# A change to a kernel

A Trainium2 kernel in raw Bass for eight cores. Each change is traced through the code before it is run; then its result is given, and at the end why.

## The inputs

From the reference program:

~~~python
D_MODEL = 1024
BATCH = 8
SEQ = 4096
DEPTH = 1
PLE_DIM = 256
D_FF = 2816
D_MIX = D_MODEL
CHUNK = 128
GM_HEADS = 4
GM_HEAD_DIM = 128
GM_WIDTH = GM_HEADS * GM_HEAD_DIM
SB_HEADS = 8
SB_HEAD_DIM = 64
SB_WIDTH = SB_HEADS * SB_HEAD_DIM
SB_BLOCK = 128
MIX_IN_WIDTH = 2 * GM_WIDTH + 3 * SB_WIDTH
EPS = 1e-6
kernel_name = "hybrid_gmlp_stickbreaking_macaron_block"
def setup_inputs(seed: int = 0) -> dict:
    key = jax.random.key(seed)
    ks = jax.random.split(key, 18)
    f32 = jnp.float32
    def nrm(k, shape, fan_in):
        return jax.random.normal(k, shape, f32) * (fan_in ** -0.5)
    def gain(k, shape):
        return jnp.ones(shape, f32) + 0.05 * jax.random.normal(k, shape, f32)
    return {
        "x": jax.random.normal(ks[0], (BATCH, SEQ, D_MODEL), f32),
        "p": jax.random.normal(ks[1], (DEPTH, BATCH, SEQ, PLE_DIM), f32),
        "ffn1_norm": gain(ks[2], (DEPTH, D_MODEL)),
        "ffn1_w_in": nrm(ks[3], (DEPTH, D_MODEL, 2 * D_FF), D_MODEL),
        "ffn1_w_out": nrm(ks[4], (DEPTH, D_FF, D_MODEL), D_FF),
        "mix_norm": gain(ks[5], (DEPTH, D_MODEL)),
        "w_mix_in": nrm(ks[6], (DEPTH, D_MODEL, MIX_IN_WIDTH), D_MODEL),
        "gmlp_v_norm": gain(ks[7], (DEPTH, GM_WIDTH)),
        "gmlp_w_s": nrm(ks[8], (DEPTH, GM_HEADS, CHUNK, CHUNK), CHUNK),
        "gmlp_b": jnp.ones((DEPTH, GM_HEADS, CHUNK), f32) + 0.1 * jax.random.normal(ks[9], (DEPTH, GM_HEADS, CHUNK), f32),
        "w_mix_out": nrm(ks[10], (DEPTH, D_MIX, D_MODEL), D_MIX),
        "ffn2_norm": gain(ks[11], (DEPTH, D_MODEL)),
        "ffn2_w_in": nrm(ks[12], (DEPTH, D_MODEL, 2 * D_FF), D_MODEL),
        "ffn2_w_out": nrm(ks[13], (DEPTH, D_FF, D_MODEL), D_FF),
        "ple_norm": gain(ks[14], (DEPTH, D_MODEL)),
        "ple_w_gate": nrm(ks[15], (DEPTH, D_MODEL, D_MODEL), D_MODEL),
        "ple_w_proj": nrm(ks[16], (DEPTH, PLE_DIM, D_MODEL), PLE_DIM),
        "final_norm": gain(ks[17], (D_MODEL,)),
    }
~~~

## The kernel

This version passes the check below. Parts that the changes do not touch are left out, as marked.

~~~python
import numpy as np
import concourse.bass as bass
import concourse.mybir as mybir
from concourse.bass_utils import run_bass_kernel_spmd
F32 = mybir.dt.float32
BF16 = mybir.dt.bfloat16
AF = mybir.ActivationFunctionType
ALU = mybir.AluOpType
D = 1024
DFF = 2816
NFF = DFF // 128
T = 512
EPS = 1e-6
RING = 12
NF = 3
NP = 4
NA = 3
NKV = 3
DELAY = 1
EARLY = 0.94
ENGS = ("pe", "act", "dve", "pool", "sp")
class Res:
    __slots__ = ("name", "w", "r")
    def __init__(self, name):
        self.name = name
        self.w = None
        self.r = {}
class Op:
    __slots__ = ("eng", "seq", "fn", "waits", "needed", "dma", "val")
class Sched:
    def __init__(self):
        self.q = {e: [] for e in ENGS}
        self.ncomp = {e: 0 for e in ENGS}
        self.obs = {e: {} for e in ENGS}
        self.dma_cnt = {}
    def op(self, eng, fn, reads=(), writes=(), dma=None, extra=()):
        o = Op()
        o.eng = eng
        o.fn = fn
        o.dma = dma
        o.needed = False
        o.val = 0
        waits = {}
        obs = self.obs[eng]
        def need(p):
            if p.dma is None:
                key = p.eng
                if p.eng == eng and eng == "pe" and dma is None:
                    return
            else:
                key = "dma:" + p.dma
            if obs.get(key, 0) >= p.seq:
                return
            cur = waits.get(key)
            if cur is None or cur.seq < p.seq:
                waits[key] = p
        for r in reads:
            if r.w is not None:
                need(r.w)
        for w in writes:
            if w.w is not None:
                need(w.w)
            for p in w.r.values():
                need(p)
        for p in extra:
            need(p)
        for key, p in waits.items():
            obs[key] = p.seq
            p.needed = True
        o.waits = list(waits.values())
        if dma is None:
            self.ncomp[eng] += 1
            o.seq = self.ncomp[eng]
            key = eng
        else:
            self.dma_cnt[dma] = self.dma_cnt.get(dma, 0) + 1
            o.seq = self.dma_cnt[dma]
            key = "dma:" + dma
        for r in reads:
            cur = r.r.get(key)
            if cur is None or cur.seq < o.seq:
                r.r[key] = o
        for w in writes:
            w.w = o
            w.r = {}
        self.q[eng].append(o)
        return o
    def emit(self, nc, block):
        sems = {e: nc.alloc_semaphore("s_" + e) for e in ENGS}
        dsems = {c: nc.alloc_semaphore("d_" + c) for c in self.dma_cnt}
# ... lines 91 to 115 left out
class Buf:
    __slots__ = ("ap", "res", "chan")
    def __init__(self, ap, res, chan=None):
        self.ap = ap
        self.res = res if isinstance(res, list) else [res]
        self.chan = chan
def f_mm(out, lhsT, rhs, start, stop, skip=False):
    if skip:
        return lambda e: e.matmul(out, lhsT, rhs, start=start, stop=stop, skip_group_check=True)
    return lambda e: e.matmul(out, lhsT, rhs, start=start, stop=stop)
def f_act(out, in_, func, bias=None, scale=None, accum_out=None):
    kw = {}
    if bias is not None:
        kw["bias"] = bias
    if scale is not None:
        kw["scale"] = scale
    if accum_out is not None:
        kw["accum_out"] = accum_out
    return lambda e: e.activation(out, in_, func, **kw)
def f_copy(out, in_):
    return lambda e: e.tensor_copy(out, in_)
def f_acopy(out, in_):
    return lambda e: e.activation(out, in_, AF.Copy)
def f_tt(out, in0, in1, op):
    return lambda e: e.tensor_tensor(out, in0, in1, op)
def f_ts(out, in0, s1, s2, op0, op1=None):
    if op1 is None:
        return lambda e: e.tensor_scalar(out, in0, s1, None, op0)
    return lambda e: e.tensor_scalar(out, in0, s1, s2, op0, op1)
def f_stt(out, in0, scalar, in1, op0, op1):
    return lambda e: e.scalar_tensor_tensor(out, in0, scalar, in1, op0, op1)
def f_scan(out, in0, in1, init, op0, op1):
    return lambda e: e.tensor_tensor_scan(out, in0, in1, init, op0, op1)
def f_dmat(out, in_):
    return lambda e: e.dma_start_transpose(out=out, in_=in_)
def f_memset(ap, v):
    return lambda e: e.memset(ap, v)
def f_dma(out, in_):
    return lambda e: e.dma_start(out=out, in_=in_)
def tile_unit_order():
# ... lines 156 to 168 left out
    for oc in range(4):
# ... lines 170 to 172 left out
    for qc in range(4):
        order.append(("mi_q", qc))
    for kc in range(4):
# ... lines 176 to 185 left out
    return order
def unit_cols(u):
    if u[0] == "out":
        return (min(u[3] * 8 + 8, NFF) - u[3] * 8) * 128
    return 1024
def build(NT, interleave_on=True):
    nc = bass.Bass("TRN2", target_bir_lowering=False)
    S_TOK = NT * T
    def din(name, shape):
        return nc.dram_tensor(name, shape, F32, kind="ExternalInput").ap()
    order = tile_unit_order()
    NU = len(order)
# ... lines 198 to 200 left out
    wpk_d = din("wpk", [NU, 128, 1024])
# ... lines 202 to 205 left out
    outT_d = nc.dram_tensor("outT", [D, S_TOK], F32, kind="ExternalOutput").ap()
    uidx = {u: i for i, u in enumerate(order)}
    wscr = nc.dram_tensor("wscr", [NU, 128, 1024], BF16).ap()
    hscr = nc.dram_tensor("hscr", [NT, D, T], F32).ap()
    kvscr = nc.dram_tensor("kvscr", [NT, 128, 4096], BF16).ap()
    off = [(nc.sbuf_base + 63) // 64 * 64]
    top = nc.sbuf_top
    def salloc(name, shape, dtype, at=None):
        esz = 4 if dtype == F32 else 2
        n = 1
        for s in shape[1:]:
            n *= s
        nbytes = n * esz
        if at is None:
            o = off[0]
            off[0] += (nbytes + 63) // 64 * 64
            assert off[0] <= top, "SBUF overflow %d > %d" % (off[0], top)
        else:
            o = at
        return nc.alloc_sbuf_tensor_at(name, shape, dtype, offset=o), o
    scanm, _ = salloc("scanm", [128, 640], BF16)
    ones_bf, _ = salloc("ones_bf", [128, 128], BF16)
    ones_bf = ones_bf[:, :]
    g32, _ = salloc("g32", [128, 40], F32)
    gvg, _ = salloc("gvg", [128, 512], F32)
    bbc, _ = salloc("bbc", [128, 4, 128], F32)
    wsT, _ = salloc("wsT", [128, 4, 128], BF16)
    ssq, _ = salloc("ssq", [128, 4], F32)
    rs1, _ = salloc("rs1", [128, 4], F32)
    junk, _ = salloc("junk", [128, 4], F32)
    biasc, _ = salloc("biasc", [128, 4], F32)
    kvcur, _ = salloc("kvcur", [128, 4, 1024], BF16)
    kvb = [salloc("kvb%d" % i, [128, 1024], BF16)[0] for i in range(NKV)]
    qT, _ = salloc("qT", [128, 4, T], BF16)
    hTb = [salloc("hT%d" % i, [128, 8, T], F32)[0] for i in range(3)]
    xnT, _ = salloc("xnT", [128, 8, T], BF16)
    mixedT, _ = salloc("mixedT", [128, 8, T], BF16)
    pT, _ = salloc("pT", [128, 2, T], BF16)
    hid, scr_off = salloc("hid", [128, NFF, T], BF16)
    efb = [salloc("ef%d" % i, [128, T], F32)[0] for i in range(2)]
    sqb = [salloc("sq%d" % i, [128, T], BF16)[0] for i in range(8)]
    rrb = [salloc("rr%d" % i, [128, T], F32)[0] for i in range(2)]
    stp = [salloc("stp%d" % i, [128, T], F32)[0] for i in range(2)]
    ring = [salloc("ring%d" % i, [128, 1024], BF16)[0] for i in range(RING)]
    Pb = [salloc("P%d" % i, [128, 2, T + 1], F32)[0] for i in range(NP)]
    Ab = [salloc("A%d" % i, [128, 2, T], BF16)[0] for i in range(NA)]
    ATb = [salloc("AT%d" % i, [128, 8, T], BF16)[0] for i in range(2)]
    fst_t = [salloc("fst%d" % i, [128, 1024], F32)[0] for i in range(NF)]
    cst = salloc("cst", [128, 768], F32, at=scr_off)[0]
    wsm = salloc("wsm", [128, 4, 128], F32, at=scr_off + 4096)[0]
    scr_res = [Res("scr%d" % i) for i in range(NFF)]
    guT = salloc("guT", [128, 4, T], BF16, at=scr_off)[0]
    guT_res = [scr_res[i] for i in range(4)]
    gvn = salloc("gvn", [128, 4, T], BF16, at=scr_off + 4096)[0]
    gvn_res = [scr_res[4 + i] for i in range(4)]
    print("SBUF used %d of %d" % (off[0], top))
    zp = [nc.alloc_psum_tensor("zp%d" % i, [128, 1024], F32) for i in range(2)]
    hbank = [nc.alloc_psum_tensor("bank%d" % i, [128, 512], F32) for i in range(4, 8)]
    banks = [zp[0][:, 0:512], zp[0][:, 512:1024], zp[1][:, 0:512], zp[1][:, 512:1024]] + [b[:, :] for b in hbank]
    bank_res = [Res("bank%d" % i) for i in range(8)]
    R_const = Res("const")
    R_g = Res("g32")
    hT_resb = [[Res("hT%d_%d" % (i, k)) for k in range(8)] for i in range(3)]
    xnT_res = [Res("xnT%d" % k) for k in range(8)]
    mixedT_res = [Res("mixedT%d" % k) for k in range(8)]
    qT_res = [Res("qT%d" % k) for k in range(4)]
    kvcur_res = [Res("kvcur%d" % k) for k in range(4)]
    kvb_res = [Res("kvb%d" % k) for k in range(NKV)]
    kvscr_res = [Res("kvscr%d" % t) for t in range(NT)]
    hscr_res = [[Res("hscr%d_%d" % (t, g)) for g in range(4)] for t in range(NT)]
    P_res = [Res("P%d" % i) for i in range(NP)]
    A_res = [Res("A%d" % i) for i in range(NA)]
    AT_res = [[Res("AT%d_%d" % (i, b)) for b in range(4)] for i in range(2)]
    pT_res = [Res("pT%d" % k) for k in range(2)]
    ef_res = [Res("ef%d" % i) for i in range(2)]
    gvt = efb[0]
    gvt_res = ef_res[0]
    sq_res = [Res("sq%d" % i) for i in range(8)]
    rr_res = [Res("rr%d" % i) for i in range(2)]
    stp_res = [Res("stp%d" % i) for i in range(2)]
    ring_res = [Res("ring%d" % i) for i in range(RING)]
    ssq_res = Res("ssq")
    rs1_res = Res("rs1")
    junk_res = Res("junk")
    misc_res = Res("misc")
    wscr_res = [Res("wscr%d" % i) for i in range(NU)]
    fst = [(fst_t[i], [Res("fst%d" % i)]) for i in range(NF)]
    cast_eng = ("dve", "pool", "act")
    class DrySched:
        def op(self, *a, **k):
            return None
    class DryRing:
        def __init__(self):
            self.stream = []
        def get(self, u):
            self.stream.append(u)
            return Buf(ring[0], ring_res[0])
        def prime(self):
            pass
    counts = {}
    def program(S, rg, dry):
        class BankPool:
            def __init__(self, ids):
                self.ids = ids
                self.i = 0
            def next(self):
                b = self.ids[self.i % len(self.ids)]
                self.i += 1
                return Buf(banks[b], bank_res[b])
        allbanks = BankPool(list(range(8)))
        pools = {}
        pools["side"] = BankPool([5, 6, 7])
        evac_i = [0]
        mode = {"inter": False}
        def evac_eng():
            evac_i[0] += 1
            if mode["inter"]:
                return "dve"
            return "act" if evac_i[0] % 2 else "dve"
        def emit_copy(eng, out, in_, reads, writes):
            if eng == "act":
                S.op("act", f_acopy(out, in_), reads=reads, writes=writes)
            else:
                S.op(eng, f_copy(out, in_), reads=reads, writes=writes)
        S.op("sp", f_dma(cst[:, :], cst_d[:, :]), writes=scr_res[0:4], dma="c0")
        S.op("sp", f_dma(g32[:, :], norms_d[:, :]), writes=[R_g], dma="c1")
        S.op("sp", f_dma(gvg[:, :], gvn_d.partition_broadcast(128)), writes=[misc_res], dma="c2")
        S.op("sp", f_dma(bbc[:, :, :].rearrange("p h t -> p (h t)"), gb_d.partition_broadcast(128)), writes=[misc_res], dma="c3")
        S.op("sp", f_dma(wsm[:, :, :], gws_d[:, :, :]), writes=scr_res[4:6], dma="c4")
        rg.prime()
        S.op("dve", f_memset(ones_bf, 1.0), writes=[R_const])
        S.op("dve", f_memset(biasc[:, 0:1], 1024.0 * EPS), writes=[R_const])
        S.op("dve", f_memset(biasc[:, 1:2], 512.0 * EPS), writes=[R_const])
        S.op("dve", f_memset(biasc[:, 2:4], 1.0), writes=[R_const])
        S.op("dve", f_copy(scanm[:, :], cst[:, 128:768]), reads=scr_res[0:4], writes=[R_const])
        S.op("dve", f_ts(g32[:, :], g32[:, :], 32.0, None, ALU.mult), reads=[R_g], writes=[R_g])
        S.op("dve", f_ts(gvg[:, :], gvg[:, :], float(np.sqrt(512.0)), None, ALU.mult), reads=[misc_res], writes=[misc_res])
        for h in range(4):
            S.op("dve", f_tt(wsT[:, h, :], wsm[:, h, :], cst[:, 0:128], ALU.mult), reads=scr_res[0:6], writes=[misc_res])
        rr_i = [0]
        def square(hb, k):
            S.op("act", f_act(sqb[k][:, :], hTb[hb][:, k, :], AF.Square), reads=[hT_resb[hb][k]], writes=[sq_res[k]])
        def warm_ln():
            S.op("act", f_act(junk[:, 0:1], biasc[:, 2:3], AF.Ln), reads=[R_const], writes=[junk_res])
        def norm_scale(bp):
            ssb = bp.next()
            r = rr_i[0] % 2
            rr_i[0] += 1
            for k in range(8):
                S.op("pe", f_mm(ssb.ap, ones_bf, sqb[k][:, :], k == 0, k == 7), reads=[sq_res[k], R_const], writes=ssb.res)
            S.op("act", f_act(rrb[r][:, :], ssb.ap, AF.Ln, bias=biasc[:, 0:1]), reads=ssb.res + [R_const], writes=[rr_res[r]])
            S.op("act", f_act(rrb[r][:, :], rrb[r][:, :], AF.Exp, scale=-0.5), reads=[rr_res[r]], writes=[rr_res[r]])
            return r
        def norm_apply(ni, hb, k, r, out, out_res):
            S.op("dve", f_stt(out, hTb[hb][:, k, :], g32[:, ni * 8 + k:ni * 8 + k + 1], rrb[r][:, :], ALU.mult, ALU.mult),
                 reads=[hT_resb[hb][k], rr_res[r], R_g], writes=[out_res])
        def norm(ni, hb, bp, r=None):
            if r is None:
                r = norm_scale(bp)
            for k in range(8):
                norm_apply(ni, hb, k, r, xnT[:, k, :], xnT_res[k])
        def proj_group(us, src, src_res, bp):
            ws = [rg.get(u) for u in us]
            bks = [bp.next() for _ in us]
# ... lines 370 to 375 left out
        def step_pending():
            if pending:
                try:
                    next(pending[0])
                except StopIteration:
                    pending.pop(0)
        def proj8(w, src, src_res, bank):
            for k in range(8):
                S.op("pe", f_mm(bank.ap, w.ap[:, k * 128:(k + 1) * 128], src[:, k, :], k == 0, k == 7),
                     reads=w.res + [src_res[k]], writes=bank.res)
        def ffn_gen(fi, ni, hb, bp, r=None):
            hT = hTb[hb]
            hT_res = hT_resb[hb]
            norm(ni, hb, bp, r)
            yield
            first = proj_group([("in", fi, 0, 0), ("in", fi, 0, 1), ("in", fi, 1, 0)], xnT, xnT_res, bp)
            yield
            for c in range(NFF):
                if c == 0:
                    bg, bu = first[0], first[1]
                else:
                    if c == 1:
                        bg = first[2]
                    else:
                        wg = rg.get(("in", fi, c, 0))
                        bg = bp.next()
                        proj8(wg, xnT, xnT_res, bg)
                        yield
                    wu = rg.get(("in", fi, c, 1))
                    bu = bp.next()
                    proj8(wu, xnT, xnT_res, bu)
                i = c % 2
                ef = efb[i][:, :]
                er = [ef_res[i]]
                S.op("act", f_act(ef, bg.ap, AF.Sigmoid), reads=bg.res, writes=er)
                S.op("dve", f_tt(ef, ef, bg.ap, ALU.mult), reads=er + bg.res, writes=er)
                S.op("dve", f_tt(hid[:, c, :], ef, bu.ap, ALU.mult), reads=er + bu.res, writes=[scr_res[c]])
                step_pending()
                yield
            while pending:
                step_pending()
            for j in range(8):
                by = bp.next()
                for piece in range(3):
                    w = rg.get(("out", fi, j, piece))
                    c0 = piece * 8
                    c1 = min(c0 + 8, NFF)
                    for c in range(c0, c1):
                        ci = c - c0
                        S.op("pe", f_mm(by.ap, w.ap[:, ci * 128:(ci + 1) * 128], hid[:, c, :], c == 0, c == NFF - 1),
                             reads=w.res + [scr_res[c]], writes=by.res)
                    if piece < 2:
                        yield
                S.op("dve", f_stt(hT[:, j, :], by.ap, 0.5, hT[:, j, :], ALU.mult, ALU.add), reads=by.res + [hT_res[j]], writes=[hT_res[j]])
                if j == 7:
                    warm_ln()
                square(hb, j)
                if j < 7:
                    yield
        def load_x(ti):
            hb = ti % 2
            for g in range(4):
                S.op("sp", f_dma(hTb[hb][:, 2 * g:2 * g + 2, :],
                                 xT_d[g * 256:(g + 1) * 256, ti * T:(ti + 1) * T].rearrange("(k p) t -> p k t", p=128)),
                     writes=[hT_resb[hb][2 * g], hT_resb[hb][2 * g + 1]], dma="x%d" % g)
        def h_pieces(ti, g):
            return hscr[ti, g * 256:(g + 1) * 256, :].rearrange("(k p) t -> p k t", p=128)
        def spill_h(ti):
            hb = ti % 2
            for g in range(4):
                S.op("sp", f_dma(h_pieces(ti, g), hTb[hb][:, 2 * g:2 * g + 2, :]),
                     reads=[hT_resb[hb][2 * g], hT_resb[hb][2 * g + 1]], writes=[hscr_res[ti][g]], dma="hs%d" % g)
        def load_h(ti, hb):
            for g in range(4):
                S.op("sp", f_dma(hTb[hb][:, 2 * g:2 * g + 2, :], h_pieces(ti, g)), reads=[hscr_res[ti][g]],
                     writes=[hT_resb[hb][2 * g], hT_resb[hb][2 * g + 1]], dma="hl%d" % g)
        def front_gen(ti, bp, r=None):
            for _ in ffn_gen(0, 0, ti % 2, bp, r):
                yield
            norm(1, ti % 2, bp)
            yield
        def run(gen):
            n = 0
            for _ in gen:
                n += 1
            return n
        def mix_front(ti, nxt):
            hb = ti % 2
            bp = allbanks
            for oc in range(4):
                w = rg.get(("mi_u", oc))
                bk = bp.next()
                proj8(w, xnT, xnT_res, bk)
                S.op("act", f_act(guT[:, oc, :], bk.ap, AF.Gelu), reads=bk.res, writes=[guT_res[oc]])
            wv = [rg.get(("mi_gv", kp)) for kp in range(4)]
            for tb in range(4):
                bk = bp.next()
                for k in range(8):
                    w = wv[k // 2]
                    S.op("pe", f_mm(bk.ap, xnT[:, k, tb * 128:(tb + 1) * 128], w.ap[:, (k % 2) * 512:(k % 2 + 1) * 512], k == 0, k == 7),
                         reads=w.res + [xnT_res[k]], writes=bk.res)
                S.op("act", f_act(gvn[:, tb, :], bk.ap, AF.Gelu), reads=bk.res, writes=[gvn_res[tb]])
                S.op("act", f_act(efb[1][:, :], gvn[:, tb, :], AF.Square, accum_out=ssq[:, tb:tb + 1]),
                     reads=[gvn_res[tb]], writes=[ef_res[1], ssq_res])
            S.op("act", f_act(rs1[:, 0:4], ssq[:, 0:4], AF.Ln, bias=biasc[:, 1:2]), reads=[ssq_res, R_const], writes=[rs1_res])
            S.op("act", f_act(rs1[:, 0:4], rs1[:, 0:4], AF.Exp, scale=-0.5), reads=[rs1_res], writes=[rs1_res])
            for tb in range(4):
                S.op("dve", f_stt(gvn[:, tb, :], gvn[:, tb, :], rs1[:, tb:tb + 1], gvg[:, :], ALU.mult, ALU.mult),
                     reads=[gvn_res[tb], rs1_res, misc_res], writes=[gvn_res[tb]])
            for qc in range(4):
                w = rg.get(("mi_q", qc))
                bk = bp.next()
                proj8(w, xnT, xnT_res, bk)
                if qc % 2:
                    S.op("act", f_act(qT[:, qc, :], bk.ap, AF.Copy, scale=0.125), reads=bk.res, writes=[qT_res[qc]])
                else:
                    S.op("dve", f_ts(qT[:, qc, :], bk.ap, 0.125, None, ALU.mult), reads=bk.res, writes=[qT_res[qc]])
            for kc in range(4):
                w = rg.get(("mi_k", kc))
                bk = bp.next()
                proj8(w, xnT, xnT_res, bk)
                emit_copy(evac_eng(), kvcur[:, kc, 0:512], bk.ap, bk.res, [kvcur_res[kc]])
            for k in range(8):
                square(nxt, k)
            pre_r.append(norm_scale(bp))
            wv = [rg.get(("mi_v", kp)) for kp in range(4)]
            for tb in range(4):
                bk = bp.next()
                for k in range(8):
                    w = wv[k // 2]
                    S.op("pe", f_mm(bk.ap, xnT[:, k, tb * 128:(tb + 1) * 128], w.ap[:, (k % 2) * 512:(k % 2 + 1) * 512], k == 0, k == 7),
                         reads=w.res + [xnT_res[k]], writes=bk.res)
                emit_copy(evac_eng(), kvcur[:, :, 512 + tb * 128:640 + tb * 128], bk.ap.rearrange("p (h d) -> p h d", h=4), bk.res, kvcur_res)
            if ti + 1 < NT:
                S.op("sp", f_dma(kvscr[ti, :, :], kvcur[:, :, :].rearrange("p h c -> p (h c)")), reads=kvcur_res, writes=[kvscr_res[ti]], dma="ks")
            for h in range(4):
                bk = bp.next()
                for tb in range(4):
                    S.op("pe", f_mm(bk.ap[:, tb * 128:(tb + 1) * 128], gvn[:, tb, h * 128:(h + 1) * 128], wsT[:, h, :], tb == 0, tb == 3),
                         reads=[gvn_res[tb], misc_res], writes=bk.res)
                for tb in range(4):
                    S.op("dve", f_tt(gvt[:, tb * 128:(tb + 1) * 128], bk.ap[:, tb * 128:(tb + 1) * 128], bbc[:, h, :], ALU.add),
                         reads=bk.res + [misc_res], writes=[gvt_res])
                S.op("dve", f_tt(mixedT[:, h, :], gvt[:, :], guT[:, h, :], ALU.mult), reads=[gvt_res, guT_res[h]], writes=[mixedT_res[h]])
        def attention_gen(ti):
            items = [(hp, c) for hp in range(4) for c in range(ti, -1, -1)]
            NI = len(items)
            N = 4 * NI
            avb = Buf(banks[4], bank_res[4])
            kvs = {}
            kvn = [0]
            old = [m for m in range(NI) if items[m][1] < ti]
            def kv_load(q):
                if q >= len(old):
                    return
                m = old[q]
                hp, c = items[m]
                i = q % NKV
                S.op("sp", f_dma(kvb[i][:, :], kvscr[c, :, hp * 1024:(hp + 1) * 1024]), reads=[kvscr_res[c]], writes=[kvb_res[i]], dma="kv%d" % i)
                kvs[m] = (kvb[i][:, :], [kvb_res[i]])
# ... lines 536 to 566 left out
            def s2(n):
# ... lines 568 to 571 left out
                P = Pb[i]
# ... lines 573 to 582 left out
            def s3(n):
                m, b = divmod(n, 4)
                w = width(n)
                A = Ab[n % NA]
                AT = ATb[m % 2]
# ... lines 588 to 594 left out
            def s4(m):
                hp, c = items[m]
                kv, kvr = kvs[m]
                AT = ATb[m % 2]
                for j in range(4):
                    t0 = j * 128 if c == ti else 0
                    for h in range(2):
                        S.op("pe", f_mm(avb.ap[h * 64:(h + 1) * 64, t0:T], kv[:, 512 + j * 128 + h * 64:512 + j * 128 + (h + 1) * 64],
                                        AT[:, 4 * h + j, t0:T], c == ti and j == 0, c == 0 and j == 3, skip=True),
                             reads=kvr + AT_res[m % 2], writes=avb.res)
                if c == 0:
                    S.op("dve", f_copy(mixedT[:, 4 + hp, :], avb.ap), reads=avb.res, writes=[mixedT_res[4 + hp]])
                if c < ti:
                    kv_load(nextq[0])
                    nextq[0] += 1
            for n in range(N + 9):
# ... lines 611 to 619 left out
                if 0 <= n - 3 < N:
                    s3(n - 3)
                if n >= 8 and n % 4 == 0 and (n - 8) // 4 < NI:
                    s4((n - 8) // 4)
                yield
        def mix_out(ti):
            hb = ti % 2
            hT = hTb[hb]
            hT_res = hT_resb[hb]
            for j in range(8):
                w = rg.get(("mo", j))
                bk = allbanks.next()
                proj8(w, mixedT, mixedT_res, bk)
                S.op("dve", f_tt(hT[:, j, :], bk.ap, hT[:, j, :], ALU.add), reads=bk.res + [hT_res[j]], writes=[hT_res[j]])
            if ti + 1 < NT:
                spill_h(ti)
        def load_p(ti):
            for kk in range(2):
                S.op("sp", f_dma(stp[kk][:, :], pT_d[kk * 128:(kk + 1) * 128, ti * T:(ti + 1) * T]), writes=[stp_res[kk]], dma="p%d" % kk)
        def ple_gen(hb, bp, after):
            hT = hTb[hb]
            hT_res = hT_resb[hb]
# ... lines 642 to 670 left out
        pre_r = []
        out_ops = []
        def final_gen(ti, hb, bp):
# ... lines 674 to 680 left out
            for g in range(4):
# ... lines 682 to 686 left out
                yield
        def back_gen(ti, hb, bp, after, r=None):
            load_p(ti)
            for _ in ffn_gen(1, 2, hb, bp, r):
                yield
            for kk in range(2):
                emit_copy("pool", pT[:, kk, :], stp[kk][:, :], [stp_res[kk]], [pT_res[kk]])
            for _ in ple_gen(hb, bp, after):
                yield
            pending.append(final_gen(ti, hb, bp))
        def interleave(key, ga, gb):
            if dry:
                na = run(ga)
                nb = run(gb)
                counts[key] = (na, nb)
                return
            na, nb = counts[key]
            mode["inter"] = True
            done_b = 0
            for i, _ in enumerate(ga):
                target = int((i + 1) * nb * EARLY / na)
                while done_b < target:
                    next(gb)
                    done_b += 1
            for _ in gb:
                pass
            mode["inter"] = False
        stages = []
        for ti in range(NT):
            st = []
            if ti + 1 < NT:
                if ti - 1 - DELAY >= 0:
                    st.append(("B", ti - 1 - DELAY, 2))
                st.append(("F", ti + 1, (ti + 1) % 2))
            else:
                for b in range(NT - 2 - DELAY, NT - 1):
                    if b >= 0:
                        st.append(("B", b, 2 if not DELAY or b == NT - 3 else NT % 2))
            stages.append(st)
        stages.append([("B", NT - 1, (NT - 1) % 2)])
        side = pools["side"]
        def dense_gen(st):
            for i, (kind, t, hb) in enumerate(st):
                if kind == "F":
                    for _ in front_gen(t, side, pre_r.pop()):
                        yield
                else:
                    if i + 1 < len(st):
                        after = st[i + 1][2]
                        if st[i + 1][0] == "F":
                            load_x(st[i + 1][1])
                    else:
                        after = None
                    for _ in back_gen(t, hb, side, after, pre_r.pop()):
                        yield
            while pending:
                step_pending()
                yield
        def prepare(st):
            kind, t, hb = st[0]
            if kind == "F":
                load_x(t)
            elif hb == 2:
                load_h(t, hb)
            if len(st) > 1 and kind == "B" and st[1][0] == "B":
                load_h(st[1][1], st[1][2])
        load_x(0)
        for k in range(8):
            square(0, k)
        run(front_gen(0, allbanks))
        for ti in range(NT):
            st = stages[ti]
            prepare(st)
            mix_front(ti, st[0][2])
            interleave(("a", ti), attention_gen(ti), dense_gen(st))
            mix_out(ti)
        for k in range(8):
            square((NT - 1) % 2, k)
        run(back_gen(NT - 1, (NT - 1) % 2, allbanks, None))
        while pending:
            step_pending()
        if not dry:
            S.op("sp", lambda e: e.nop(), extra=out_ops[-4:])
    dr = DryRing()
    program(DrySched(), dr, True)
    stream = dr.stream
    seen = set()
    first_occ = []
    for u in stream:
        first_occ.append(u not in seen)
        seen.add(u)
    conv_list = [L for L in range(len(stream)) if first_occ[L]]
    conv_pos = {L: i for i, L in enumerate(conv_list)}
    S = Sched()
    class Ring:
        def __init__(self):
            self.consumed = 0
            self.loaded = 0
            self.f32_loaded = 0
        def f32_load(self):
            i = self.f32_loaded
            if i >= len(conv_list):
                return
            uu = stream[conv_list[i]]
            ncols = unit_cols(uu)
            ft, fres = fst[i % NF]
            S.op("sp", f_dma(ft[:, 0:ncols], wpk_d[uidx[uu], :, 0:ncols]), writes=fres, dma="f%d" % (i % NF))
            self.f32_loaded += 1
        def prime(self):
            for _ in range(NF):
                self.f32_load()
        def get(self, u):
            idx = self.consumed
            assert stream[idx] == u, (stream[idx], u)
            self.consumed += 1
            lim = min(idx + RING - 4, len(stream))
            while self.loaded < lim:
                L = self.loaded
                uu = stream[L]
                ui = uidx[uu]
                ncols = unit_cols(uu)
                sl = L % RING
                if first_occ[L]:
                    i = conv_pos[L]
                    while self.f32_loaded < i + 1:
                        self.f32_load()
                    ft, fres = fst[i % NF]
                    ce = cast_eng[i % 3]
                    if ce == "act":
                        S.op("act", f_acopy(ring[sl][:, 0:ncols], ft[:, 0:ncols]), reads=fres, writes=[ring_res[sl]])
                    else:
                        S.op(ce, f_copy(ring[sl][:, 0:ncols], ft[:, 0:ncols]), reads=fres, writes=[ring_res[sl]])
                    if NT > 1:
                        S.op("sp", f_dma(wscr[ui, :, 0:ncols], ring[sl][:, 0:ncols]), reads=[ring_res[sl]], writes=[wscr_res[ui]], dma="w%d" % sl)
                    while self.f32_loaded < min(i + 1 + NF, len(conv_list)):
                        self.f32_load()
                else:
                    S.op("sp", f_dma(ring[sl][:, 0:ncols], wscr[ui, :, 0:ncols]), reads=[wscr_res[ui]], writes=[ring_res[sl]], dma="w%d" % sl)
                self.loaded += 1
            sl = idx % RING
            return Buf(ring[sl], ring_res[sl])
# ... lines 828 to 831 left out
_CACHE = {}
# ... lines 833 to 843 left out
        kind = u[0]
# ... lines 845 to 848 left out
        elif kind in ("mi_u", "mi_q", "mi_k"):
            v = byk(w["mi"], {"mi_u": 0, "mi_q": 1024, "mi_k": 1536}[kind] + u[1] * 128, 128)
        elif kind in ("mi_gv", "mi_v"):
# ... lines 852 to 860 left out
def make_in_maps(inputs, NT, cores):
    f = lambda a: np.ascontiguousarray(np.asarray(a, dtype=np.float32))
    S_TOK = NT * T
# ... lines 864 to 894 left out
def kernel(**inputs):
    NT = 8
    if NT not in _CACHE:
# ... lines 898 to 900 left out
    res = run_bass_kernel_spmd(nc, in_maps, core_ids=list(range(8)))
# ... lines 902 to 904 left out
~~~

## The check

Each version is built for the chip and then run in the instruction-level simulator with its race detector on. The run must end, and the outputs must be finite and agree with the reference within bounds. A version can fail by a data race, a semaphore race, a deadlock, NaN or inf, wrong values, a read of memory that it has not written, or a refusal by the build. The simulator fills memory that was never written with NaN and refuses most reads of bytes that still belong to an earlier tile.

## Change 1, to the kernel above

~~~diff
--- before.py
+++ after.py
@@ -12,11 +12,9 @@
 T = 512
 EPS = 1e-6
 RING = 12
-NF = 3
 NP = 4
 NA = 3
 NKV = 3
-DELAY = 1
 EARLY = 0.94
 ENGS = ("pe", "act", "dve", "pool", "sp")
 class Res:
@@ -236,10 +234,11 @@
     biasc, _ = salloc("biasc", [128, 4], F32)
     kvcur, _ = salloc("kvcur", [128, 4, 1024], BF16)
     kvb = [salloc("kvb%d" % i, [128, 1024], BF16)[0] for i in range(NKV)]
-    qT, _ = salloc("qT", [128, 4, T], BF16)
+    qTb = [salloc("qT%d" % i, [128, 4, T], BF16)[0] for i in range(2)]
     hTb = [salloc("hT%d" % i, [128, 8, T], F32)[0] for i in range(3)]
     xnT, _ = salloc("xnT", [128, 8, T], BF16)
-    mixedT, _ = salloc("mixedT", [128, 8, T], BF16)
+    gmo = [salloc("gmo%d" % i, [128, 4, T], BF16)[0] for i in range(2)]
+    sbo, _ = salloc("sbo", [128, 4, T], BF16)
     pT, _ = salloc("pT", [128, 2, T], BF16)
     hid, scr_off = salloc("hid", [128, NFF, T], BF16)
     efb = [salloc("ef%d" % i, [128, T], F32)[0] for i in range(2)]
@@ -250,7 +249,6 @@
     Pb = [salloc("P%d" % i, [128, 2, T + 1], F32)[0] for i in range(NP)]
     Ab = [salloc("A%d" % i, [128, 2, T], BF16)[0] for i in range(NA)]
     ATb = [salloc("AT%d" % i, [128, 8, T], BF16)[0] for i in range(2)]
-    fst_t = [salloc("fst%d" % i, [128, 1024], F32)[0] for i in range(NF)]
     cst = salloc("cst", [128, 768], F32, at=scr_off)[0]
     wsm = salloc("wsm", [128, 4, 128], F32, at=scr_off + 4096)[0]
     scr_res = [Res("scr%d" % i) for i in range(NFF)]
@@ -267,8 +265,9 @@
     R_g = Res("g32")
     hT_resb = [[Res("hT%d_%d" % (i, k)) for k in range(8)] for i in range(3)]
     xnT_res = [Res("xnT%d" % k) for k in range(8)]
-    mixedT_res = [Res("mixedT%d" % k) for k in range(8)]
-    qT_res = [Res("qT%d" % k) for k in range(4)]
+    gmo_res = [[Res("gmo%d_%d" % (i, k)) for k in range(4)] for i in range(2)]
+    sbo_res = [Res("sbo%d" % k) for k in range(4)]
+    qTb_res = [[Res("qT%d_%d" % (i, k)) for k in range(4)] for i in range(2)]
     kvcur_res = [Res("kvcur%d" % k) for k in range(4)]
     kvb_res = [Res("kvb%d" % k) for k in range(NKV)]
     kvscr_res = [Res("kvscr%d" % t) for t in range(NT)]
@@ -278,8 +277,6 @@
     AT_res = [[Res("AT%d_%d" % (i, b)) for b in range(4)] for i in range(2)]
     pT_res = [Res("pT%d" % k) for k in range(2)]
     ef_res = [Res("ef%d" % i) for i in range(2)]
-    gvt = efb[0]
-    gvt_res = ef_res[0]
     sq_res = [Res("sq%d" % i) for i in range(8)]
     rr_res = [Res("rr%d" % i) for i in range(2)]
     stp_res = [Res("stp%d" % i) for i in range(2)]
@@ -289,8 +286,6 @@
     junk_res = Res("junk")
     misc_res = Res("misc")
     wscr_res = [Res("wscr%d" % i) for i in range(NU)]
-    fst = [(fst_t[i], [Res("fst%d" % i)]) for i in range(NF)]
-    cast_eng = ("dve", "pool", "act")
     class DrySched:
         def op(self, *a, **k):
             return None
@@ -300,8 +295,6 @@
         def get(self, u):
             self.stream.append(u)
             return Buf(ring[0], ring_res[0])
-        def prime(self):
-            pass
     counts = {}
     def program(S, rg, dry):
         class BankPool:
@@ -315,13 +308,6 @@
         allbanks = BankPool(list(range(8)))
         pools = {}
         pools["side"] = BankPool([5, 6, 7])
-        evac_i = [0]
-        mode = {"inter": False}
-        def evac_eng():
-            evac_i[0] += 1
-            if mode["inter"]:
-                return "dve"
-            return "act" if evac_i[0] % 2 else "dve"
         def emit_copy(eng, out, in_, reads, writes):
             if eng == "act":
                 S.op("act", f_acopy(out, in_), reads=reads, writes=writes)
@@ -332,10 +318,9 @@
         S.op("sp", f_dma(gvg[:, :], gvn_d.partition_broadcast(128)), writes=[misc_res], dma="c2")
         S.op("sp", f_dma(bbc[:, :, :].rearrange("p h t -> p (h t)"), gb_d.partition_broadcast(128)), writes=[misc_res], dma="c3")
         S.op("sp", f_dma(wsm[:, :, :], gws_d[:, :, :]), writes=scr_res[4:6], dma="c4")
-        rg.prime()
         S.op("dve", f_memset(ones_bf, 1.0), writes=[R_const])
         S.op("dve", f_memset(biasc[:, 0:1], 1024.0 * EPS), writes=[R_const])
-        S.op("dve", f_memset(biasc[:, 1:2], 512.0 * EPS), writes=[R_const])
+        S.op("dve", f_memset(biasc[:, 1:2], 2048.0 * EPS), writes=[R_const])
         S.op("dve", f_memset(biasc[:, 2:4], 1.0), writes=[R_const])
         S.op("dve", f_copy(scanm[:, :], cst[:, 128:768]), reads=scr_res[0:4], writes=[R_const])
         S.op("dve", f_ts(g32[:, :], g32[:, :], 32.0, None, ALU.mult), reads=[R_g], writes=[R_g])
@@ -432,8 +417,10 @@
                 square(hb, j)
                 if j < 7:
                     yield
+        def hbuf(t):
+            return 0 if t == 0 else 1 if t % 2 else 2
         def load_x(ti):
-            hb = ti % 2
+            hb = hbuf(ti)
             for g in range(4):
                 S.op("sp", f_dma(hTb[hb][:, 2 * g:2 * g + 2, :],
                                  xT_d[g * 256:(g + 1) * 256, ti * T:(ti + 1) * T].rearrange("(k p) t -> p k t", p=128)),
@@ -441,7 +428,7 @@
         def h_pieces(ti, g):
             return hscr[ti, g * 256:(g + 1) * 256, :].rearrange("(k p) t -> p k t", p=128)
         def spill_h(ti):
-            hb = ti % 2
+            hb = hbuf(ti)
             for g in range(4):
                 S.op("sp", f_dma(h_pieces(ti, g), hTb[hb][:, 2 * g:2 * g + 2, :]),
                      reads=[hT_resb[hb][2 * g], hT_resb[hb][2 * g + 1]], writes=[hscr_res[ti][g]], dma="hs%d" % g)
@@ -450,23 +437,29 @@
                 S.op("sp", f_dma(hTb[hb][:, 2 * g:2 * g + 2, :], h_pieces(ti, g)), reads=[hscr_res[ti][g]],
                      writes=[hT_resb[hb][2 * g], hT_resb[hb][2 * g + 1]], dma="hl%d" % g)
         def front_gen(ti, bp, r=None):
-            for _ in ffn_gen(0, 0, ti % 2, bp, r):
-                yield
-            norm(1, ti % 2, bp)
+            for _ in ffn_gen(0, 0, hbuf(ti), bp, r):
+                yield
+            norm(1, hbuf(ti), bp)
             yield
         def run(gen):
             n = 0
             for _ in gen:
                 n += 1
             return n
-        def mix_front(ti, nxt):
-            hb = ti % 2
-            bp = allbanks
+        def gelu2(out, bk, i, writes):
+            ef = efb[i][:, :]
+            er = [ef_res[i]]
+            S.op("act", f_act(ef, bk.ap, AF.Erf, scale=float(np.sqrt(0.5))), reads=bk.res, writes=er)
+            S.op("dve", f_stt(out, ef, 1.0, bk.ap, ALU.add, ALU.mult), reads=er + bk.res, writes=writes)
+        def mix_front_gen(ti, nxt, bp):
+            qT = qTb[ti % 2]
+            qT_res = qTb_res[ti % 2]
             for oc in range(4):
                 w = rg.get(("mi_u", oc))
                 bk = bp.next()
                 proj8(w, xnT, xnT_res, bk)
-                S.op("act", f_act(guT[:, oc, :], bk.ap, AF.Gelu), reads=bk.res, writes=[guT_res[oc]])
+                gelu2(guT[:, oc, :], bk, oc % 2, [guT_res[oc]])
+                yield
             wv = [rg.get(("mi_gv", kp)) for kp in range(4)]
             for tb in range(4):
                 bk = bp.next()
@@ -474,30 +467,31 @@
                     w = wv[k // 2]
                     S.op("pe", f_mm(bk.ap, xnT[:, k, tb * 128:(tb + 1) * 128], w.ap[:, (k % 2) * 512:(k % 2 + 1) * 512], k == 0, k == 7),
                          reads=w.res + [xnT_res[k]], writes=bk.res)
-                S.op("act", f_act(gvn[:, tb, :], bk.ap, AF.Gelu), reads=bk.res, writes=[gvn_res[tb]])
-                S.op("act", f_act(efb[1][:, :], gvn[:, tb, :], AF.Square, accum_out=ssq[:, tb:tb + 1]),
-                     reads=[gvn_res[tb]], writes=[ef_res[1], ssq_res])
-            S.op("act", f_act(rs1[:, 0:4], ssq[:, 0:4], AF.Ln, bias=biasc[:, 1:2]), reads=[ssq_res, R_const], writes=[rs1_res])
-            S.op("act", f_act(rs1[:, 0:4], rs1[:, 0:4], AF.Exp, scale=-0.5), reads=[rs1_res], writes=[rs1_res])
-            for tb in range(4):
-                S.op("dve", f_stt(gvn[:, tb, :], gvn[:, tb, :], rs1[:, tb:tb + 1], gvg[:, :], ALU.mult, ALU.mult),
-                     reads=[gvn_res[tb], rs1_res, misc_res], writes=[gvn_res[tb]])
+                gelu2(gvn[:, tb, :], bk, tb % 2, [gvn_res[tb]])
+                S.op("act", f_act(efb[tb % 2][:, :], gvn[:, tb, :], AF.Square, accum_out=ssq[:, tb:tb + 1]),
+                     reads=[gvn_res[tb]], writes=[ef_res[tb % 2], ssq_res])
+                yield
             for qc in range(4):
                 w = rg.get(("mi_q", qc))
                 bk = bp.next()
                 proj8(w, xnT, xnT_res, bk)
-                if qc % 2:
-                    S.op("act", f_act(qT[:, qc, :], bk.ap, AF.Copy, scale=0.125), reads=bk.res, writes=[qT_res[qc]])
-                else:
-                    S.op("dve", f_ts(qT[:, qc, :], bk.ap, 0.125, None, ALU.mult), reads=bk.res, writes=[qT_res[qc]])
+                S.op("act", f_act(qT[:, qc, :], bk.ap, AF.Copy, scale=0.125), reads=bk.res, writes=[qT_res[qc]])
+                square(nxt, 2 * qc)
+                square(nxt, 2 * qc + 1)
+                yield
+            S.op("act", f_act(rs1[:, 0:4], ssq[:, 0:4], AF.Ln, bias=biasc[:, 1:2]), reads=[ssq_res, R_const], writes=[rs1_res])
+            S.op("act", f_act(rs1[:, 0:4], rs1[:, 0:4], AF.Exp, scale=-0.5), reads=[rs1_res], writes=[rs1_res])
+            pre_r.append(norm_scale(bp))
+            for tb in range(4):
+                S.op("dve", f_stt(gvn[:, tb, :], gvn[:, tb, :], rs1[:, tb:tb + 1], gvg[:, :], ALU.mult, ALU.mult),
+                     reads=[gvn_res[tb], rs1_res, misc_res], writes=[gvn_res[tb]])
+            yield
             for kc in range(4):
                 w = rg.get(("mi_k", kc))
                 bk = bp.next()
                 proj8(w, xnT, xnT_res, bk)
-                emit_copy(evac_eng(), kvcur[:, kc, 0:512], bk.ap, bk.res, [kvcur_res[kc]])
-            for k in range(8):
-                square(nxt, k)
-            pre_r.append(norm_scale(bp))
+                emit_copy("act", kvcur[:, kc, 0:512], bk.ap, bk.res, [kvcur_res[kc]])
+                yield
             wv = [rg.get(("mi_v", kp)) for kp in range(4)]
             for tb in range(4):
                 bk = bp.next()
@@ -505,7 +499,8 @@
                     w = wv[k // 2]
                     S.op("pe", f_mm(bk.ap, xnT[:, k, tb * 128:(tb + 1) * 128], w.ap[:, (k % 2) * 512:(k % 2 + 1) * 512], k == 0, k == 7),
                          reads=w.res + [xnT_res[k]], writes=bk.res)
-                emit_copy(evac_eng(), kvcur[:, :, 512 + tb * 128:640 + tb * 128], bk.ap.rearrange("p (h d) -> p h d", h=4), bk.res, kvcur_res)
+                emit_copy("act", kvcur[:, :, 512 + tb * 128:640 + tb * 128], bk.ap.rearrange("p (h d) -> p h d", h=4), bk.res, kvcur_res)
+                yield
             if ti + 1 < NT:
                 S.op("sp", f_dma(kvscr[ti, :, :], kvcur[:, :, :].rearrange("p h c -> p (h c)")), reads=kvcur_res, writes=[kvscr_res[ti]], dma="ks")
             for h in range(4):
@@ -513,11 +508,16 @@
                 for tb in range(4):
                     S.op("pe", f_mm(bk.ap[:, tb * 128:(tb + 1) * 128], gvn[:, tb, h * 128:(h + 1) * 128], wsT[:, h, :], tb == 0, tb == 3),
                          reads=[gvn_res[tb], misc_res], writes=bk.res)
-                for tb in range(4):
-                    S.op("dve", f_tt(gvt[:, tb * 128:(tb + 1) * 128], bk.ap[:, tb * 128:(tb + 1) * 128], bbc[:, h, :], ALU.add),
-                         reads=bk.res + [misc_res], writes=[gvt_res])
-                S.op("dve", f_tt(mixedT[:, h, :], gvt[:, :], guT[:, h, :], ALU.mult), reads=[gvt_res, guT_res[h]], writes=[mixedT_res[h]])
+                ef = efb[h % 2]
+                S.op("dve", f_tt(ef[:, :].rearrange("p (b t) -> p b t", b=4), bk.ap.rearrange("p (b t) -> p b t", b=4),
+                                 bbc[:, h:h + 1, :].broadcast_to([128, 4, 128]), ALU.add),
+                     reads=bk.res + [misc_res], writes=[ef_res[h % 2]])
+                S.op("dve", f_stt(gmo[ti % 2][:, h, :], ef[:, :], 0.5, guT[:, h, :], ALU.mult, ALU.mult),
+                     reads=[ef_res[h % 2], guT_res[h]], writes=[gmo_res[ti % 2][h]])
+                yield
         def attention_gen(ti):
+            qT = qTb[ti % 2]
+            qT_res = qTb_res[ti % 2]
             items = [(hp, c) for hp in range(4) for c in range(ti, -1, -1)]
             NI = len(items)
             N = 4 * NI
@@ -603,7 +603,7 @@
                                         AT[:, 4 * h + j, t0:T], c == ti and j == 0, c == 0 and j == 3, skip=True),
                              reads=kvr + AT_res[m % 2], writes=avb.res)
                 if c == 0:
-                    S.op("dve", f_copy(mixedT[:, 4 + hp, :], avb.ap), reads=avb.res, writes=[mixedT_res[4 + hp]])
+                    S.op("dve", f_copy(sbo[:, hp, :], avb.ap), reads=avb.res, writes=[sbo_res[hp]])
                 if c < ti:
                     kv_load(nextq[0])
                     nextq[0] += 1
@@ -623,13 +623,16 @@
                     s4((n - 8) // 4)
                 yield
         def mix_out(ti):
-            hb = ti % 2
+            hb = hbuf(ti)
             hT = hTb[hb]
             hT_res = hT_resb[hb]
             for j in range(8):
                 w = rg.get(("mo", j))
                 bk = allbanks.next()
-                proj8(w, mixedT, mixedT_res, bk)
+                for k in range(8):
+                    src = gmo[ti % 2][:, k, :] if k < 4 else sbo[:, k - 4, :]
+                    res = gmo_res[ti % 2][k] if k < 4 else sbo_res[k - 4]
+                    S.op("pe", f_mm(bk.ap, w.ap[:, k * 128:(k + 1) * 128], src, k == 0, k == 7), reads=w.res + [res], writes=bk.res)
                 S.op("dve", f_tt(hT[:, j, :], bk.ap, hT[:, j, :], ALU.add), reads=bk.res + [hT_res[j]], writes=[hT_res[j]])
             if ti + 1 < NT:
                 spill_h(ti)
@@ -701,7 +704,6 @@
                 counts[key] = (na, nb)
                 return
             na, nb = counts[key]
-            mode["inter"] = True
             done_b = 0
             for i, _ in enumerate(ga):
                 target = int((i + 1) * nb * EARLY / na)
@@ -710,59 +712,57 @@
                     done_b += 1
             for _ in gb:
                 pass
-            mode["inter"] = False
         stages = []
         for ti in range(NT):
             st = []
             if ti + 1 < NT:
-                if ti - 1 - DELAY >= 0:
-                    st.append(("B", ti - 1 - DELAY, 2))
-                st.append(("F", ti + 1, (ti + 1) % 2))
+                if ti >= 2:
+                    st.append(("B", ti - 2, 0))
+                st.append(("F", ti + 1, hbuf(ti + 1)))
             else:
-                for b in range(NT - 2 - DELAY, NT - 1):
-                    if b >= 0:
-                        st.append(("B", b, 2 if not DELAY or b == NT - 3 else NT % 2))
+                st.append(("B", NT - 3, 0))
+                st.append(("B", NT - 2, hbuf(NT - 2)))
             stages.append(st)
-        stages.append([("B", NT - 1, (NT - 1) % 2)])
         side = pools["side"]
-        def dense_gen(st):
+        def load_stage(stage):
+            kind, t, hb = stage
+            if kind == "F":
+                load_x(t)
+            else:
+                load_h(t, hb)
+        def dense_gen(ti):
+            st = stages[ti]
             for i, (kind, t, hb) in enumerate(st):
                 if kind == "F":
                     for _ in front_gen(t, side, pre_r.pop()):
                         yield
                 else:
+                    after = None
                     if i + 1 < len(st):
                         after = st[i + 1][2]
-                        if st[i + 1][0] == "F":
-                            load_x(st[i + 1][1])
-                    else:
-                        after = None
+                        load_stage(st[i + 1])
                     for _ in back_gen(t, hb, side, after, pre_r.pop()):
                         yield
+            if ti + 1 < NT:
+                load_stage(stages[ti + 1][0])
+                for _ in mix_front_gen(ti + 1, stages[ti + 1][0][2], side):
+                    yield
             while pending:
                 step_pending()
                 yield
-        def prepare(st):
-            kind, t, hb = st[0]
-            if kind == "F":
-                load_x(t)
-            elif hb == 2:
-                load_h(t, hb)
-            if len(st) > 1 and kind == "B" and st[1][0] == "B":
-                load_h(st[1][1], st[1][2])
         load_x(0)
         for k in range(8):
             square(0, k)
+        load_x(1)
         run(front_gen(0, allbanks))
+        run(mix_front_gen(0, hbuf(1), allbanks))
         for ti in range(NT):
-            st = stages[ti]
-            prepare(st)
-            mix_front(ti, st[0][2])
-            interleave(("a", ti), attention_gen(ti), dense_gen(st))
+            interleave(("a", ti), attention_gen(ti), dense_gen(ti))
             mix_out(ti)
+        last = hbuf(NT - 1)
         for k in range(8):
-            square((NT - 1) % 2, k)
-        run(back_gen(NT - 1, (NT - 1) % 2, allbanks, None))
+            square(last, k)
+        run(back_gen(NT - 1, last, allbanks, None))
         while pending:
             step_pending()
         if not dry:
@@ -775,26 +775,11 @@
     for u in stream:
         first_occ.append(u not in seen)
         seen.add(u)
-    conv_list = [L for L in range(len(stream)) if first_occ[L]]
-    conv_pos = {L: i for i, L in enumerate(conv_list)}
     S = Sched()
     class Ring:
         def __init__(self):
             self.consumed = 0
             self.loaded = 0
-            self.f32_loaded = 0
-        def f32_load(self):
-            i = self.f32_loaded
-            if i >= len(conv_list):
-                return
-            uu = stream[conv_list[i]]
-            ncols = unit_cols(uu)
-            ft, fres = fst[i % NF]
-            S.op("sp", f_dma(ft[:, 0:ncols], wpk_d[uidx[uu], :, 0:ncols]), writes=fres, dma="f%d" % (i % NF))
-            self.f32_loaded += 1
-        def prime(self):
-            for _ in range(NF):
-                self.f32_load()
         def get(self, u):
             idx = self.consumed
             assert stream[idx] == u, (stream[idx], u)
@@ -807,19 +792,9 @@
                 ncols = unit_cols(uu)
                 sl = L % RING
                 if first_occ[L]:
-                    i = conv_pos[L]
-                    while self.f32_loaded < i + 1:
-                        self.f32_load()
-                    ft, fres = fst[i % NF]
-                    ce = cast_eng[i % 3]
-                    if ce == "act":
-                        S.op("act", f_acopy(ring[sl][:, 0:ncols], ft[:, 0:ncols]), reads=fres, writes=[ring_res[sl]])
-                    else:
-                        S.op(ce, f_copy(ring[sl][:, 0:ncols], ft[:, 0:ncols]), reads=fres, writes=[ring_res[sl]])
+                    S.op("pool", f_dma(ring[sl][:, 0:ncols], wpk_d[ui, :, 0:ncols]), writes=[ring_res[sl]], dma="g%d" % sl)
                     if NT > 1:
                         S.op("sp", f_dma(wscr[ui, :, 0:ncols], ring[sl][:, 0:ncols]), reads=[ring_res[sl]], writes=[wscr_res[ui]], dma="w%d" % sl)
-                    while self.f32_loaded < min(i + 1 + NF, len(conv_list)):
-                        self.f32_load()
                 else:
                     S.op("sp", f_dma(ring[sl][:, 0:ncols], wscr[ui, :, 0:ncols]), reads=[wscr_res[ui]], writes=[ring_res[sl]], dma="w%d" % sl)
                 self.loaded += 1
~~~

### Trace

1. The diff, hunk by hunk.
- `NF`, `DELAY`, the `fst` staging, `cast_eng`, `prime`, `evac_eng` and `mode` are removed.
- `qT` becomes `qTb[2]`; `mixedT` becomes `gmo[2]` plus `sbo`, each with new `Res`; `gvt` is removed.
- `biasc[:, 1:2]` becomes `2048.0 * EPS`.
- `hbuf(t)` gives 0 for tile 0, 1 for odd tiles, 2 for even tiles; it is used by `load_x`, `spill_h`, `front_gen`, `mix_out`.
- `gelu2` uses Erf on ACT and an stt on DVE, through `efb`.
- `mix_front` becomes a generator; `gmo` takes a factor 0.5; the bias add broadcasts `bbc`.
- `attention_gen` picks `qTb[ti % 2]` and writes `sbo`; `kvcur` stays single.
- `mix_out` reads `gmo` and `sbo`.
- `stages` and `dense_gen` are rewritten; `mix_front_gen(ti + 1)` now runs inside the interleave with `attention_gen(ti)`.
- The ring's first load is a pool DMA from f32 `wpk_d` to bf16 `ring`, channels `g%d`.

2. Ordering model. `Sched.op` waits on the last writer and on readers in trace order, so declared accesses are ordered. A buffer overwritten too early in trace order gives ordered but wrong data. `emit` is partly left out.

3. Space and semaphores. SBUF per partition: `qTb` +4096, `gmo`+`sbo` 12288 against 8192 (+4096), `fst` −12288; net −4096. Channels: 3 `f` removed, 12 `g` added; the printed channels total about 50, against the 256 semaphores on the core, of which some are reserved. Both fit.

4. Cast DMA. The Trainium skill, "DMA: Bandwidth & Descriptors", states that a cast during DMA must be issued from GpSimd; the op is on "pool". It writes `ring_res[sl]`, and the `wscr` store reads that resource, so it waits. Reuse of `g%d` on a slot waits for the earlier writer of that slot. The staging waits left with the staging buffers.

5. Arithmetic. `(erf(x/√2) + 1) * x` is 2·gelu. For v, ssq = 4s, and `Ln` with bias 2048·EPS then `Exp(-0.5)` gives 1/(2·√(s + 512·EPS)), which cancels the factor 2. For u, `f_stt(gmo, ef, 0.5, guT, mult, mult)` cancels it. `gelu2`'s stt has one PSUM input. The bias add has one PSUM input, and `broadcast_to` is only on a source; whether DVE takes a zero step, the Trainium skill does not say. `efb` use is declared on `ef_res` in every new op, including the Square that follows.

6. Unit order. `mi_u, mi_gv, mi_q, mi_k, mi_v` are requested as before, and the stream comes from the dry run. With `interleave` dry, only the dense side prints `rg.get`, so the order assert holds. Four `wv` handles are held; the lookahead `idx + RING - 4` loads up to idx+7, i.e. the slot of idx−5, while held ones are idx−3..idx. No held slot is replaced.

7. hT buffers by trip.
- ti=0: F(1) on 1 (loaded by `load_x(1)`, squared in the prologue). Then `load_stage(stages[1][0])` = `load_x(2)` into 2. `mix_out(0)` uses 0 and spills.
- ti=1: F(2) on 2; then `stages[2][0]` = B(0, 0), `load_h(0, 0)` after spill 0 through `hscr_res`. `mix_out(1)` on 1.
- ti=2: B(0) on 0, `load_x(3)` into 1, already spilled. F(3), then `load_h(1, 0)` into 0. Is `final_gen(0)` finished with buffer 0? It was appended to `pending` at the end of B, and F's `ffn_gen` holds `while pending: step_pending()` before its output loop, so it drains first.
- ti=6: B(4) on 0, F(7) on 1, `load_h(5, 0)`; tile 6 lives in 2.
- ti=7: B(5, 0), `load_h(6, 2)` after spill 6; tile 7 stays in 1. `final_gen(5)` drains in B(6)'s ffn.
No buffer holds two live tiles.

8. `pre_r` and `rrb`. Each `mix_front_gen` pushes once and the first stage of the next dense run pops. The push for a second stage lies in the left-out `ple_gen`. After the push in `mix_front_gen`, no printed `norm_scale` runs before the pop, unless `pending` holds work; step 7 shows it is empty there for ti<7. `xnT` is written by `norm(1, ...)` at the end of F(ti+1) and read directly by `mix_front_gen(ti + 1)`. `guT`/`gvn` alias `hid` under `scr_res`, after ffn's last read.

9. PSUM. Inside the interleave `mix_front_gen` uses `side` = banks 5, 6, 7; `avb` is bank 4. Each bank is evacuated before its `yield`. The gate group `tb == 0, tb == 3` on disjoint columns is unchanged in form: one first matmul clears the bits, and the others overwrite. No new bank conflict in the printed lines.

10. `qTb`, `gmo`, `sbo`. Tile ti+1 writes parity (ti+1)%2 while attention and `mix_out(ti)` read ti%2. `sbo` is written by attention(ti) for hp 0..3 and read by `mix_out(ti)` before attention(ti+1). These are separated.

11. `kvcur`. Does attention(ti) read `kvcur` while `mix_front_gen(ti + 1)` rewrites it? `old = [m ... if items[m][1] < ti]` limits `kv_load` to earlier chunks, and the store is under `if ti + 1 < NT`, so tile 7 has no `kvscr` copy. `s4` reads `kvs[m]` for every item, with V at `512 + j * 128 + h * 64`, the layout written to `kvcur[:, :, 512 + tb * 128:...]`. For c == ti the line that sets `kvs[m]` is left out (536 to 566), and the diff does not touch it; `kvcur` is the only printed buffer holding the current tile's K and V.

12. Interleave positions, ti=0. NI=4, N=16, na=25; all items are diagonal, item m = hp. `s4(m)` runs at n = 8, 12, 16, 20. Dense yields: ffn 2 + 1 + 1 + 20·2 = 44, output loop 8·2 + 7 = 23, norm 1, total 68; `mix_front_gen` 4+4+4+1+4+4+4 = 25; nb = 93. Dense steps 82..85 write K of kc 0..3, steps 86..89 write V for tb 0..3 across all hp.
Targets `int((i+1)·93·0.94/25)`: after n=20, 73; n=21, 76; n=22, 80; n=23, 83; n=24, 87. The last `s4` at n=20 precedes step 82. Tile 0 is clean in trace order, and the write waits on readers if they declare `kvcur_res`.

13. Other trips. Diagonal item of hp=3 is m = 3(ti+1), `s4` at n = 12(ti+1)+8, na = 16(ti+1)+9. The first overwrite of hp=3's V is step nb−7, of its K nb−8.
- ti=1: na=41, n=32; 32 earlier targets give int(32·87.42/41) = 68, below 85.
- ti=6: na=121, n=92; fraction 92/121·0.94 = 0.71 of nb. With nb larger through B, nb−12 is a fraction above 0.87.
Every diagonal read is traced before the first `kvcur` write. Step 11's suspicion closes on these counts. The remaining items read `kvb`, loaded from `kvscr[c]`, c<ti, stored in earlier trips under `kvscr_res`.

14. ACT neighbours. Erf sits among attention's activations; `s2` is mostly left out. A missing table load would give wrong values, and the Trainium skill, "ScalarE: Activation LUTs", states that a compiler pass normally places loads. Erf is listed there in the sigmoid set.

15. Weighing. No printed line yields a fault certain on every schedule. The riskiest new access is the write to `kvcur` during attention(ti), closed by `target = int((i + 1) * nb * EARLY / na)`, which places it after the last diagonal `s4`. Residual risks are a build refusal of Erf or `broadcast_to`, and left-out lines naming removed objects. The forecast is a pass.

Verdict before the run: it passes the check (chance of passing: 72 in 100).

### Result

The version failed with a semaphore race.

~~~text
SemaphoreRace: Activation (I-18674) waits for semaphore $110 d_x0 >= 16, which can be met by SP (I-32359) (incremented it to 16) and also by SP (I-32363) (incremented it to 32): on hardware the wait may pass after either.
~~~

## Trying a fix

The Activation's wait for `d_x0 >= 16` is most likely the first `square(0, k)`, which needs piece 0 of tile 0. SP I-32359 is then that load in `load_x(0)`, and SP I-32363, four instructions later, is piece 0 of `load_x(1)`. Both use channel `"x%d" % g`, but tile 1 goes to the untouched buffer 1, so `Sched.op` gives the second DMA no wait. Its increment is ordered neither after the Activation's wait nor after the first increment. The added line `load_x(1)` ahead of `run(front_gen(0, allbanks))` set this off, for all four pieces. A repair can separate the counts of concurrent loads. Naming the channel by buffer keeps the early load; reuse is then ordered by that buffer's resources. `load_h(6, 2)` follows the spill of tile 6, hence the squares that waited for `load_h(5, 0)`, so `hl` needs no change.

~~~diff
--- before.py
+++ after.py
@@ -425,5 +425,5 @@
                 S.op("sp", f_dma(hTb[hb][:, 2 * g:2 * g + 2, :],
                                  xT_d[g * 256:(g + 1) * 256, ti * T:(ti + 1) * T].rearrange("(k p) t -> p k t", p=128)),
-                     writes=[hT_resb[hb][2 * g], hT_resb[hb][2 * g + 1]], dma="x%d" % g)
+                     writes=[hT_resb[hb][2 * g], hT_resb[hb][2 * g + 1]], dma="x%d_%d" % (hb, g))
         def h_pieces(ti, g):
             return hscr[ti, g * 256:(g + 1) * 256, :].rearrange("(k p) t -> p k t", p=128)
~~~

Tiles 0 and 1 now count on separate semaphores. A channel is used again only when its own buffer is overwritten, and that load waits for the buffer's last writers and readers. The four `x` channels become twelve, about 58 printed DMA channels against the 256 semaphores on the core, of which some are reserved, with no new space. `ks`, `kv`, `w` and `g` reuse is ordered through their resources. The remaining risk is a second fault in left-out lines or in values that this race hid. Chance of passing: 84 in 100.

The patched version passed the check.

The run confirms that per-buffer `x` channels cure the fault with the early load kept, and passes with `hs` and `hl` unrenamed; it was not run on a chip. The patch adds no wait and gives up no overlap. The message names only `d_x0`; the other three pieces follow from the code. The forecast's "about 58 printed DMA channels" is wrong: the printed names come to 55, which still fits.

## Why change 1 failed

The rule that decides the case is in the Trainium skill, "DMA: Bandwidth & Descriptors": up to 16 engines each add 1, so a second DMA's early completions can fill the first's count. A chip could therefore square stale `hTb[0]` bytes (not run).

Before the change `load_x(1)` came from `prepare`, after `run(front_gen(0, allbanks))`. By then SP had waited in its `wscr` stores on ACT casts queued behind the squares.

The trace in hindsight. Step 2 went wrong: "waits on the last writer and on readers in trace order, so declared accesses are ordered." It assumed that a wait keyed `"dma:" + p.dma` identifies one DMA. `Sched.op` makes a DMA wait for the previous one on its channel only through a `Res` or `extra`, never because the channel is the same. Where a wait names only the earlier count, sharing is safe only if the later DMA is ordered after that wait, or after the increments that the wait counted.

Step 7 met the line, "loaded by `load_x(1)`, squared in the prologue", and checked only buffer lifetimes. Step 3 counted channels but did not check reuse, and step 4 checked reuse only for `g%d`. Step 1 omitted the new position of `load_x(1)`. Step 15, whose residual risks are only a build refusal and left-out lines, therefore missed a fault that stands in printed lines.

The deciding counts of steps 12 and 13 hold on recount (68 + 25 = 93; targets 73, 76, 80, 83, 87). The patched version keeps the same `kvcur` overlap and passes.

To carry over. When a change issues a DMA earlier and its completion semaphore is shared across buffers, check that the later DMA is ordered after each wait for the earlier count, or after the increments which that wait counts. For a load into a fresh buffer, buffer tracking gives no such order.
